# A change to a kernel

A Trainium2 kernel in raw Bass. Each change is traced through the code before it is run; then its result is given, and at the end why.

## The inputs

From the reference program:

~~~python
D_MODEL = 1024
BATCH = 1
SEQ = 1024
DEPTH = 1
HEAD_DIM = 64
ROPE_THETA = 10000.0
NORM_EPS = 1e-6
NEG_INF = -1e30
BIG = 1e4
NSA_HEADS = 8
NSA_KV_HEADS = 2
NSA_GROUP = NSA_HEADS // NSA_KV_HEADS
CMP_BLOCK = 32
CMP_STRIDE = 16
CMP_HIDDEN = 256
SLC_BLOCK = 64
SLC_TOPN = 8
SLC_LOCAL = 2
WINDOW = 512
NSA_QCHUNK = 64
DSA_HEADS = 8
IDX_HEADS = 4
IDX_DIM = 64
DSA_TOPK_MAX = 256
DSA_QCHUNK = 128
D_FF = -(-8 * D_MODEL // (3 * 256)) * 256
IN_SPLIT = (
    NSA_HEADS * HEAD_DIM,
    NSA_KV_HEADS * HEAD_DIM,
    NSA_KV_HEADS * HEAD_DIM,
    NSA_KV_HEADS * HEAD_DIM,
    NSA_KV_HEADS * HEAD_DIM,
    NSA_KV_HEADS * HEAD_DIM,
    NSA_KV_HEADS * HEAD_DIM,
    3 * NSA_HEADS,
    DSA_HEADS * HEAD_DIM,
    HEAD_DIM,
    HEAD_DIM,
    IDX_HEADS * IDX_DIM,
    IDX_DIM,
    IDX_HEADS,
    2 * D_MODEL,
)
D_IN = sum(IN_SPLIT)
kernel_name = 'hybrid_nsa_dsa_gated_block'
_drawn_inputs = setup_inputs
def setup_inputs(seed: int = 0) -> dict:
    key = jax.random.key(seed)
    ks = jax.random.split(key, 17)
    f32 = jnp.float32
    def w(k, shape, fan_in):
        return jax.random.normal(k, shape, f32) * fan_in ** -0.5
    def gain(k, shape):
        return 1.0 + 0.05 * jax.random.normal(k, shape, f32)
    return {
        'x': jax.random.normal(ks[0], (BATCH, SEQ, D_MODEL), f32),
        'norm_mix': gain(ks[1], (DEPTH, D_MODEL)),
        'w_in': w(ks[2], (DEPTH, D_MODEL, D_IN), D_MODEL),
        'cmp_pos_k': 0.1 * jax.random.normal(ks[3], (DEPTH, CMP_BLOCK, HEAD_DIM), f32),
        'cmp_w1_k': w(ks[4], (DEPTH, CMP_BLOCK * HEAD_DIM, CMP_HIDDEN), CMP_BLOCK * HEAD_DIM),
        'cmp_w2_k': w(ks[5], (DEPTH, CMP_HIDDEN, HEAD_DIM), CMP_HIDDEN),
        'cmp_pos_v': 0.1 * jax.random.normal(ks[6], (DEPTH, CMP_BLOCK, HEAD_DIM), f32),
        'cmp_w1_v': w(ks[7], (DEPTH, CMP_BLOCK * HEAD_DIM, CMP_HIDDEN), CMP_BLOCK * HEAD_DIM),
        'cmp_w2_v': w(ks[8], (DEPTH, CMP_HIDDEN, HEAD_DIM), CMP_HIDDEN),
        'w_branch_nsa': w(ks[9], (DEPTH, NSA_HEADS * HEAD_DIM, D_MODEL), NSA_HEADS * HEAD_DIM),
        'w_branch_dsa': w(ks[10], (DEPTH, DSA_HEADS * HEAD_DIM, D_MODEL), DSA_HEADS * HEAD_DIM),
        'w_out': w(ks[11], (DEPTH, D_MODEL, D_MODEL), D_MODEL),
        'norm_ffn': gain(ks[12], (DEPTH, D_MODEL)),
        'w_gate': w(ks[13], (DEPTH, D_MODEL, D_FF), D_MODEL),
        'w_up': w(ks[14], (DEPTH, D_MODEL, D_FF), D_MODEL),
        'w_down': w(ks[15], (DEPTH, D_FF, D_MODEL), D_FF),
        'norm_final': gain(ks[16], (D_MODEL,)),
    }
def setup_inputs(seed=0):
    import zlib
    import numpy as np
    out = dict(_drawn_inputs(seed))
    spreads = {}
    factors = {'norm_mix': 3.323, 'cmp_pos_k': 8.0, 'cmp_pos_v': 3.856, 'norm_ffn': 3.703}
    for name, (base, spread) in spreads.items():
        noise = np.random.default_rng([zlib.crc32(name.encode()), seed]).standard_normal(out[name].shape)
        drawn = base * np.exp(spread * noise) if base else spread * noise
        out[name] = __import__('jax').numpy.asarray(drawn.astype(out[name].dtype))
    for name, factor in factors.items():
        out[name] = (out[name] * factor).astype(out[name].dtype)
    return out
~~~

## The kernel

This version passes the check below. Parts that the changes do not touch are left out, as marked.

~~~python
from contextlib import ExitStack
import numpy as np
from concourse import mybir
F32 = mybir.dt.float32
F32R = mybir.dt.float32r
BF16 = mybir.dt.bfloat16
I32 = mybir.dt.int32
ALU = mybir.AluOpType
ACT = mybir.ActivationFunctionType
X = mybir.AxisListType.X
P = 128
HD = 64
NEG = -1e30
# ... lines 14 to 17 left out
def hybrid_block(nc, A, out, scratch):
    _, S, D = A["x"].shape
# ... lines 20 to 22 left out
    H, KV, G = 8, 2, 4
# ... lines 24 to 26 left out
    SLC, NSLC, TOPN = 64, S // 64, 8
# ... lines 28 to 46 left out
    def sb(stack, name, shape, dt=F32):
        return stack.enter_context(nc.sbuf_tensor(name, shape, dt))
# ... lines 49 to 65 left out
    v_slc = sb(mix, "v_slc", [P, NT, KV * HD])
    with ExitStack() as s:
        xsq = sb(s, "x_squares", [P, D])
    v_win = sb(mix, "v_win", [P, NT, KV * HD])
# ... lines 70 to 82 left out
    slcb = sb(mix, "slc_bias", [P, KV, S])
# ... lines 84 to 86 left out
    xTh = sb(one, "xTh", [P, KT, S], F32R)
    xTl = sb(one, "xTl", [P, KT, S], F32R)
    RAW, RING = 2, 4
    def ring_memory(stack, tag):
        raw = [sb(stack, f"{tag}_raw{n}", [P, 1024]) for n in range(RAW)]
        pairs = [[sb(stack, f"{tag}_{part}{n}", [P, 1024], F32R) for part in ("hi", "lo")] for n in range(RING)]
        return raw, [hi for hi, _ in pairs], [lo for _, lo in pairs]
    raw1, hi1, lo1 = ring_memory(one, "w1")
    zs = [sb(one, f"z{n}", [P, 512]) for n in range(2)]
    rot = sb(one, "rotated", [P, 512])
    ro = [sb(one, f"roped{n}", [P, 512]) for n in range(2)]
    blk = [sb(one, f"blocks{n}", [P, 8, P], F32R) for n in range(3)]
    kcvc = [sb(one, f"kcvc{n}", [P, 2 * P]) for n in range(3)]
    cosT = sb(one, "cosT", [P, NT, HD])
    sinT = sb(one, "sinT", [P, NT, HD])
    with ExitStack() as s:
        iqT = sb(s, "iqT", [P, IH, S], F32R)
        ikT = sb(s, "ikT", [P, 2, S], F32R)
    with ExitStack() as s:
        tq = [sb(s, f"turned{n}", [P, 8, P], F32R) for n in range(2)]
        gst = [sb(s, f"gate_out{n}", [P, 512]) for n in range(2)]
        tk_gt = sb(s, "above", [P, S])
        tk_eq = sb(s, "equal", [P, S])
        tk_cum = sb(s, "equal_so_far", [P, S])
    one.close()
    att = ExitStack()
    with ExitStack() as s:
        w2c = [sb(s, f"cmp_w2_{n}", [P, HH, 2, HD]) for n in "kv"]
        posc = [sb(s, f"cmp_pos_{n}", [P, CBLK]) for n in "kv"]
        xc = [sb(s, f"cmp_x_{n}", [P, JP, KV, 64]) for n in "kv"]
        hid_k = sb(s, "cmp_hid_k", [P, HH, KV * 64])
        hid_v = sb(s, "cmp_hid_v", [P, HH, KV, 2, 64])
    yTh, yTl, y_raw = {}, {}, {}
    for set_ in ("nsa", "dsa"):
        yTh[set_, 0] = sb(att, f"yTh0_{set_}", [P, KT // 2, HALF], F32R)
        yTl[set_, 0] = sb(att, f"yTl0_{set_}", [P, KT // 2, HALF], F32R)
        with ExitStack() as s:
            y_raw[set_] = sb(s, f"y_raw_{set_}", [P, KT // 2, HALF])
        yTl[set_, 1] = sb(att, f"yTl1_{set_}", [P, KT // 2, HALF], F32R)
    PT = 8
    with ExitStack() as s:
        pT = [sb(s, f"pT{n}", [P, 512]) for n in range(PT)]
    for set_ in ("nsa", "dsa"):
        yTh[set_, 1] = sb(att, f"yTh1_{set_}", [P, KT // 2, HALF], F32R)
    with ExitStack() as s:
        w1c = [sb(s, f"cmp_w1_{n}", [P, JP, HH * P]) for n in "kv"]
    kT = {a: sb(att, f"kT_{a}", [P, KV, 2, S], F32R) for a in ("win", "slc")}
    work = ExitStack()
    SR = 6
    s_sb = [sb(work, f"s{n}", [P, S]) for n in range(SR)]
# ... lines 137 to 143 stand in the diff
    r_wide = sb(work, "row_factors_wide", [P, H, HD])
    c_st = sb(work, "c_st", [P, 4, H])
    pg = sb(work, "p_group", [P, KV, 68])
    bs = sb(work, "blk_score", [P, KV, NSLC])
    rk = sb(work, "rank", [P, KV, NSLC])
# ... lines 149 to 155 stand in the diff
    sb(work, "skip_merged", [P, HALF + 2 * HALF])
# ... lines 157 to 163 stand in the diff
    NF = FT // 2
    late = ExitStack()
    raw2, hi2, lo2 = ring_memory(late, "w2")
    with ExitStack() as s:
        p1_odd = sb(s, "p1_odd", [P, 2, HALF])
        u2 = sb(s, "u2", [P, 2, HALF])
        u3 = sb(s, "u3", [P, 2, HALF])
        cg = {b: sb(s, f"gate_{b}", [P, HALF]) for b in ("22", "21")}
        a11_odd = sb(s, "a11_odd", [P, HALF])
        cg["12"] = sb(s, "gate_12", [P, HALF])
        cu = {b: sb(s, f"act_{b}", [P, HALF]) for b in ("22", "21", "12")}
        asum = {n: sb(s, f"act_sum{n}", [P, HALF]) for n in (1, 2, 4)}
    hrow = sb(late, "h", [P, NT, D])
    with ExitStack() as s:
        q1 = sb(s, "wd_11", [P, NF, HALF])
    bh = sb(late, "bh", [P, KT, HALF], F32R)
    bl = sb(late, "bl", [P, KT, HALF], F32R)
    with ExitStack() as s:
        act_raw = [sb(s, f"act_raw{n}", [P, HALF]) for n in range(6)]
    a1_odd = sb(late, "a1_odd", [P, 1024])
    a2_odd = sb(late, "a2_odd", [P, 1024])
    a21 = sb(late, "a21", [P, 1024])
    a22 = sb(late, "a22", [P, 1024])
    a11_even = sb(late, "a11_even", [P, HALF])
    p1_even = sb(late, "p1_even", [P, 2, HALF])
    with ExitStack() as s:
        ma = sb(s, "ma", [P, HALF])
        mb = sb(s, "mb", [P, HALF])
    ws = {n: sb(late, f"w_sum{n}", [P, 1024]) for n in (1, 2, 3)}
    with ExitStack() as s:
        gain2 = sb(s, "gain2", [P, D])
    with ExitStack() as s:
        u11_first = [sb(s, f"up_11_{n}", [P, HALF]) for n in range(2)]
    ws[4] = sb(late, "w_sum4", [P, 1024])
    with ExitStack() as s:
        mTh = sb(s, "mTh", [P, KT, S], F32R)
        mTl = sb(s, "mTl", [P, KT, S], F32R)
        squares = sb(s, "squares", [P, D])
        mf = [sb(s, f"merged{n}", [P, HALF]) for n in range(2)]
        gl = [sb(s, f"gates{n}", [P, 2, HALF]) for n in range(2)]
        xl = [gl[n][:, 0, :] for n in range(2)]
    with ExitStack() as s:
        q2 = sb(s, "wd_12", [P, NF, HALF])
        sb(s, "skip_wd", [P, HALF])
        q3 = sb(s, "wd_22", [P, NF, HALF])
    th, tl = {}, {}
    for b in ("T2", "T3", "T1", "T4", "B22"):
        th[b] = sb(late, f"{b}_hi", [P, KT // 2, HALF], F32R)
        tl[b] = sb(late, f"{b}_lo", [P, KT // 2, HALF], F32R)
    late.close()
# ... lines 214 to 462 left out
    bs_done, rank_done = sem("blk_score_done"), sem("rank_done")
    dve_seq, pool_seq = sem("dve_seq"), sem("pool_seq")
# ... lines 465 to 486 left out
    tt_ps, th_done, tl_done = sem("tt_ps"), sem("th"), sem("tl")
    a1_in, a2_in = [sem(f"a1_in{n}") for n in range(2)], [sem(f"a2_in{n}") for n in range(2)]
    a21_in, a22_in = sem("a21_in"), sem("a22_in")
    ws_done, wh_done, wl_done = sem("w_sums"), sem("wh"), sem("wl")
    f_ps, p1_done, s11_done, c11_done = sem("f_ps"), sem("p1_copied"), sem("silu_11"), sem("act_11")
    g11_done, u11_done, v_done = sem("gate_11"), sem("up_11"), sem("u2_and_p5")
    u2_done, u3_done = sem("u2"), sem("u3")
    c22_done, c21_done, c12_done = sem("c22"), sem("c21"), sem("c12")
    silu_done, prod_done, as_done = sem("silu"), sem("act"), sem("act_sums")
    st11 = [sem(f"stored_a11_{n}") for n in range(2)]
    st = {p_: sem(f"stored_p{p_}") for p_ in (2, 3, 4, 5, 6, 7)}
    ar_in = [sem(f"act_in{n}") for n in range(6)]
    q1_in, q2_in, q3_in = [sem(f"wd1_in{n}") for n in range(len(wd_pieces))], sem("wd2_in"), sem("wd3_in")
    ah_done, al_done, dh_done, dl_done, ds_done = sem("act_hi"), sem("act_lo"), sem("wd_hi"), sem("wd_lo"), sem("wd_sums")
    h_back = sem("h_back")
    k_ps, d_ps, d_done, out_ready, stored = sem("k_ps"), sem("d_ps"), sem("d_done"), sem("out_ready"), sem("stored")
    hg_done, half_ready, r_done = sem("half_by_gain"), sem("half_ready"), sem("row_factor")
    qD = {"nsa": scratch["q_nsa"], "dsa": scratch["q_dsa"]}
    kD = {"slc": scratch["k_slc"], "win": scratch["k_win"]}
    gD = scratch["gates"]
    hD, aD = scratch["h"], scratch["act"]
    for n in range(len(items1)):
        if n < NCH:
            ch, a = n // 4, n % 4
            w1.gone.append((w1.freed, 3 * ch + a + 1) if a < 3 else (z_ps, 8 * ch + 8))
        else:
            w1.gone.append((g_ps, 2 * (n - NCH) + 2))
    w2.gone = [(m_ps, m + 1) for m in m_last]
    frees = 0
    for n in range(2):
        w2.gone += [(w2.freed, frees + 1), (w2.freed, frees + 2), (w2.freed, frees + 3), (o_ps, NT * (n + 1))]
        frees += 3
    def u11(f):
        return u11_first[f] if f < 2 else cg["12"]
    def block_of(n):
        f, p_ = fseq[n]
        if p_ in (1, 2):
            return (a1 if p_ == 1 else a2)[f % 2]
        return a22 if p_ == 4 else ws[W_SUM[p_]]
    def tbank(g):
        b, j = tgroups[g]
        return (psA, psT)[j % 2][:, 0, :] if b == "B22" else (psA, psT)[g % 2][:, 2 + g // 2 % 2, :]
    def wd_of(name):
        return {"q1": q1, "q2": q2, "q3": q3}[name]
    def piece_of(k):
        return [n for n, (c, e) in enumerate(wd_pieces) if c <= k < e][0]
    sums_seq = [(q, k) for q, k in dseq if q in D_SUMS]
    sum_no = nth(sums_seq)
    block = ctx.enter_context(nc.Block())
    def tok(i):
        return slice(P * i, P * (i + 1))
    def heads(ap, n):
        return ap.rearrange("p (h d) -> p h d", h=n)
    N_CONST1 = 9
    N_CONST6 = N_CONST1 + 2 + 11
    def windows(eng, n, u, done):
        for g in range(KV):
            src = kcvcT[HD * g:HD * (g + 1), n, :].rearrange("p (c s) -> p s c", s=CSTR)
            for j in range(2):
                eng.tensor_tensor(
                    xc[n][HD * u:HD * (u + 1), 8 * j:8 * j + 8, g, 0:NW], src[:, u::2, j:j + NW],
                    posc[n][HD * g:HD * (g + 1), CSTR * j + u:CSTR * (j + 1):2].unsqueeze(2).to_broadcast([HD, 8, NW]),
                    ALU.add).then_inc(done, 1)
    def of_job(j):
        u, k, nk = jobs[j]
        return units[u], k, nk, nk * 2 * P
    def roped(q, col, w):
        return (kcvc[q % 3] if zsteps[q][0] == CMP and col == 0 else ro[q % 2])[:, col:col + w]
    @block.sync
    def _(sp):
        def load_x(i):
            if i >= XR:
                sp.wait_ge(xs_done, i - XR + 1)
            sp.dma_start(xr[i % XR][:], x_rows[i]).then_inc(x_in[i % XR], 16)
        load_x(0)
        w1.load(sp, 0)
        sp.dma_start(gain1[:], A["norm_mix"][0:1, :].to_broadcast([P, D])).then_inc(gain_in, 16)
        w1.load(sp, 1)
        load_x(1)
        load_x(2)
        load_x(3)
        sp.dma_start(cosT[:], A["rope_cos"].rearrange("(i p) d -> p i d", p=P)).then_inc(table_in, 16)
        sp.dma_start(sinT[:], A["rope_sin"].rearrange("(i p) d -> p i d", p=P)).then_inc(table_in, 16)
        w1.load(sp, 2)
        w1.load(sp, 3)
        load_x(4)
        load_x(5)
        w1.load(sp, 4)
        w1.load(sp, 5)
        load_x(6)
        load_x(7)
        def spill(q):
            c, i = zsteps[q]
            if c == IDX:
                return
            sp.wait_ge(zt_out, turned[q, 0] if c in (CMP, WKV) else turned[q, 1])
            n = spills[q] - 1
            t = tq[n % 2]
            if c in (QA, QB):
                dst, src = qD["nsa" if c == QA else "dsa"][i], t[:].rearrange("p b t -> p (b t)")
            else:
                dst, src = kD["slc" if c == CMP else "win"][:, :, tok(i)], t[:, 0:4, :]
            sp.dma_start(dst, src.bitcast(F32)).then_inc(spilled[n % 2], 16)
        for q in range(Z_STEPS + 4):
            if q < Z_STEPS:
                for n in load_at(q):
                    w1.load(sp, n)
            if q == Z_STEPS:
# ... lines 595 to 644 left out
        sp.wait_ge(bs_done, NT - TOPN // 2)
        sp.wait_ge(rank_done, NT - TOPN // 2)
# ... lines 647 to 658 left out
        sp.dma_start(gain2[:], A["norm_ffn"][0:1, :].to_broadcast([P, D])).then_inc(gain_in, 16)
# ... lines 660 to 757 left out
        for n in range(6, len(dseq)):
# ... lines 759 to 773 left out
            if n == H_AT + HT:
                sp.wait_ge(wl_done, NFS)
                sp.dma_start(gain2[:], A["norm_final"].rearrange("(a d) -> a d", a=1).to_broadcast([P, D]))\
# ... lines 777 to 795 left out
    def _(pool):
        total = [0]
        def made(ins):
            ins.then_inc(consts, 1)
            total[0] += 1
            pool.wait_ge(consts, total[0])
        def select(ap, keep, fill, first, per_row, pattern):
            made(pool.affine_select(out=ap, in_=ap, compare_op=keep, fill=fill, base=first,
                                    pattern=pattern, channel_multiplier=per_row))
        made(pool.memset(ident[:], 0.0))
        select(ident[:], ALU.not_equal, 1.0, 0, 1, [[-1, P]])
        made(pool.memset(causal[:], 0.0))
        select(causal[:, S - P:S], ALU.is_ge, NEG, 0, 1, [[-1, P]])
        made(pool.memset(winb[:], 0.0))
        select(winb[:, WIN:WIN + P], ALU.is_ge, NEG, 0, 1, [[-1, P]])
        select(winb[:, 0:P], ALU.is_gt, NEG, 0, -1, [[1, P]])
        made(pool.memset(cmpb[:], 0.0))
        select(cmpb[:], ALU.is_ge, NEG, 1 - CBLK, 1, [[P, NT], [-CSTR, 64]])
        def rope_cos(q):
            c, i = zsteps[q]
            pool.wait_ge(z_out, q + 1)
            if q == 0:
                pool.wait_ge(table_in, 32)
            if q >= 2:
                pool.wait_ge(bl_done, q - 1)
            if c == CMP and cmps[q] > 3:
                pool.wait_ge(zt_ps, turned[q - 3, 1])
            for col, n in ROPED[c]:
                w = n * HD
                last = nc.gpsimd.tensor_tensor(heads(roped(q, col, w), n), heads(zs[q % 2][:, col:col + w], n),
                                               cosT[:, i, :].unsqueeze(1).to_broadcast([P, n, HD]), ALU.mult)
            last.then_inc(cos_done, 1)
        for n in range(RING):
            w1.split_lo(pool, n)
        for q in range(Z_STEPS):
            front, behind = split_at(q)
            for n in front:
                w1.split_lo(pool, n)
            rope_cos(q)
            for n in behind:
                w1.split_lo(pool, n)
            if q == NT - 1:
                for n in (5, 6, 7):
                    w1.split_lo(pool, n)
        w1.split_lo(pool, NCH + 3)
        for g in range(G_STEPS):
            for n in w1.due(Z_STEPS + g, RING):
                w1.split_lo(pool, n)
        pool.wait_ge(g_ps, G_STEPS)
        pool.wait_ge(table_in, 16 * 6)
        pool.wait_ge(zt_out, len(turned))
        for n in range(2):
# ... lines 848 to 855 stand in the diff
            made(pool.memset(set_blk[:], BIG))
            select(set_blk[:], ALU.is_ge, NEG, 0, 1, [[P, NT], [-SLC, NSLC]])
            select(set_blk[:, :, 1:NSLC], ALU.is_gt, 0.0, 3 * SLC, -1, [[-P, NT], [SLC, NSLC - 1]])
            made(pool.memset(pg[:], 0.0))
            made(pool.memset(seen[:], 1.0))
            select(seen[:], ALU.is_ge, 0.0, 1 - CBLK, 1, [[0, 1]])
        seq = [0]
        def then(ins):
            ins.then_inc(pool_seq, 1)
            seq[0] += 1
            pool.wait_ge(pool_seq, seq[0])
        def block_scores(i):
            head = c_p[:].rearrange("p (a g) w -> p g a w", a=KV)
            then(nc.gpsimd.tensor_tensor(pg[:, :, 1:65], head[:, 0], head[:, 1], ALU.add))
            for g in range(2, G):
                then(nc.gpsimd.tensor_tensor(pg[:, :, 1:65], pg[:, :, 1:65], head[:, g], ALU.add))
            then(nc.gpsimd.tensor_tensor(bs[:], pg[:, :, 0:64:4], pg[:, :, 1:65:4], ALU.add))
            for k in (2, 3, 4):
                then(nc.gpsimd.tensor_tensor(bs[:], bs[:], pg[:, :, k:k + 64:4], ALU.add))
            then(nc.gpsimd.tensor_tensor(bs[:], bs[:], free_blk[:, i, :].unsqueeze(1).to_broadcast([P, KV, NSLC]), ALU.mult))
            nc.gpsimd.tensor_tensor(bs[:], bs[:], set_blk[:, i, :].unsqueeze(1).to_broadcast([P, KV, NSLC]), ALU.add)\
                .then_inc(bs_done, 1)
        def block_bias(i):
            n, w = 2 * (i + 1), P * (i + 1)
            pool.wait_ge(rank_done, i - TOPN // 2 + 1)
            pool.wait_ge(s_done, ND + 16 * i)
            for a in range(KV):
                last = nc.gpsimd.tensor_copy(slcb[:, a, 0:w].rearrange("p (j s) -> p j s", s=SLC),
                                      rk[:, a, 0:n].unsqueeze(2).to_broadcast([P, n, SLC]))
            then(last)
            for a in range(KV):
                last = nc.gpsimd.tensor_tensor(slcb[:, a, w - P:w], slcb[:, a, w - P:w], causal[:, S - P:S], ALU.add)
            last.then_inc(sb_done, 1)
        for u in range(STEPS6):
            if u in X_AT:
                n, r = X_AT.index(u) // 2, X_AT.index(u) % 2
                lows, wides = sum(1 for v in range(u) if y_of(v - 1)), sum(1 for v in range(u) if tile_of(v, R_LAG))
                if lows:
                    pool.wait_ge(yl_done, lows)
                if wides:
                    pool.wait_ge(wide_done, wides)
                windows(nc.gpsimd, n, r, (cx_k, cx_v)[n])
                pool.wait_ge((cx_k, cx_v)[n], 4 * (r + 1))
            if u == MASKS_AT:
                block_masks()
            i = cmp_tile(u, C_MAX)
            if i is not None:
                pool.wait_ge(cm_done, i + 1)
                nc.gpsimd.tensor_tensor(c_s[:], c_s[:], c_st[:, 0, :].unsqueeze(2).to_broadcast([P, H, 64]), ALU.subtract)\
                    .then_inc(cs_out, 1)
            i = cmp_tile(u, C_RECIP)
            if i is not None:
                pool.wait_ge(cr_done, i + 1)
                then(nc.gpsimd.tensor_tensor(c_p[:], c_p[:], c_st[:, 2, :].unsqueeze(2).to_broadcast([P, H, 64]), ALU.mult))
                nc.gpsimd.tensor_tensor(c_s[:], c_p[:], nsa_gate[:, i, 0:H].unsqueeze(2).to_broadcast([P, H, 64]), ALU.mult)\
                    .then_inc(cp_done, 1)
                if i >= TOPN // 2:
                    block_scores(i)
            i = cmp_tile(u - 2, C_RANK)
            if i is not None and i >= TOPN // 2:
                block_bias(i)
            if tile_of(u, R_LAG):
                a, i = tile_of(u, R_LAG)
                t = t6[a, i]
                r = psum_r[:, BR[a], i, :].unsqueeze(2).to_broadcast([P, H, HD])
# ... lines 921 to 925 left out
                else:
                    branch = 1 if a == "slc" else 2
                    gate = nsa_gate[:, i, H * branch:H * (branch + 1)].unsqueeze(2).to_broadcast([P, H, HD])
                    nc.gpsimd.tensor_tensor(r_wide[:], r, gate, ALU.mult).then_inc(wide_done, 1)
# ... lines 930 to 970 left out
        for n in range(len(dseq)):
# ... lines 972 to 976 left out
            if q == 6 and HALF_AT < k <= HALF_AT + HT:
# ... lines 978 to 980 left out
                nc.gpsimd.tensor_tensor(hrow[:, i, HALF:D], hrow[:, i, HALF:D], gain2[:, HALF:D], ALU.mult).then_inc(hg_done, 1)
    @block.scalar
    def _(act):
# ... lines 984 to 1020 left out
        def block_hi(q):
# ... lines 1022 to 1028 left out
            for col, b in KBLK[c]:
                last = a_.copy(t[:, b, :].rearrange("p (r d) -> p r d", r=2),
                               r[:, col:col + HD].unsqueeze(1).to_broadcast([P, 2, HD]))
# ... lines 1032 to 1117 left out
        for u in range(STEPS6):
            if u - 1 == CH_AT:
                act.wait_ge(t_ps, g6["ch", 0, 0] + 1)
                ps = psT[:, g6["ch", 0, 0] % 3, :].rearrange("p (n a g w) -> p n a g w", n=2, a=HH, g=KV)
                a_.activation(hid_k[:].rearrange("p a (g w) -> p a g w", g=KV), ps[:, 0], ACT.Gelu_apprx_tanh)
# ... lines 1123 to 1125 left out
            if u - 1 == CK_AT:
                act.wait_ge(t_ps, g6["ck", 0, 0] + 1)
                a_.copy(kcm[:, :, 0, :], psT[:, g6["ck", 0, 0] % 3, 0:P].rearrange("p (g w) -> p g w", g=KV))\
# ... lines 1129 to 1175 left out
            if i is not None:
                act.wait_ge(cs_out, i + 1)
                if i > TOPN // 2:
                    act.wait_ge(bs_done, i - TOPN // 2)
# ... lines 1180 to 1316 left out
    def _(pe):
# ... lines 1318 to 1470 left out
        for u in range(STEPS6):
# ... lines 1472 to 1522 left out
            if u == CK_AT:
# ... lines 1524 to 1528 left out
                for g in range(KV):
# ... lines 1530 to 1533 left out
            for g in range(KV):
# ... lines 1535 to 1680 left out
        last = 3
# ... lines 1682 to 1694 left out
    def _(dve):
        v_ = nc.vector
        seq = [0]
        def signal(ins):
            ins.then_inc(dve_seq, 1)
            seq[0] += 1
            return seq[0]
        def then(ins):
            ins.then_inc(dve_seq, 1)
            seq[0] += 1
            dve.wait_ge(dve_seq, seq[0])
        def rstd(st, c):
            then(v_.reciprocal(st[:, 3, c], st[:, 2, c]))
            then(v_.tensor_tensor(st[:, 4, c], st[:, 3, c], st[:, 3, c], ALU.mult))
            then(v_.tensor_tensor(st[:, 4, c], st[:, 4, c], st[:, 1, c], ALU.mult))
            then(v_.tensor_scalar(st[:, 4, c], st[:, 4, c], -0.5, 1.5, ALU.mult, ALU.add))
            then(v_.tensor_tensor(st[:, 3, c], st[:, 3, c], st[:, 4, c], ALU.mult))
        def x_scaled(i):
            c = slice(i, i + 1)
            dve.wait_ge(sq_done, i + 1)
            v_.tensor_scalar(stat[:, 1, c], stat[:, 0, c], 1.0 / D, EPS, ALU.mult, ALU.add).then_inc(var_done, 1)
# ... lines 1716 to 1722 left out
            v_.scalar_tensor_tensor(out=xs[i % 2][:], in0=xr[i % XR][:], scalar=stat[:, 3, c], in1=gain1[:],
                                    op0=ALU.mult, op1=ALU.mult).then_inc(xs_done, 1)
# ... lines 1725 to 1730 left out
        def rope(q):
# ... lines 1732 to 1743 left out
            for col, n in ROPED[c]:
                w = n * HD
                src, tmp = heads(z[:, col:col + w], n), heads(rot[:, col:col + w], n)
                for lo_, hi_ in ((0, HD // 2), (HD // 2, 0)):
                    sin = sinT[:, i, lo_:lo_ + HD // 2].unsqueeze(1).to_broadcast([P, n, HD // 2])
                    last = v_.tensor_tensor(tmp[:, :, lo_:lo_ + HD // 2], src[:, :, hi_:hi_ + HD // 2], sin, ALU.mult)
            then(last)
# ... lines 1751 to 1755 left out
        def block_lo(q):
# ... lines 1757 to 1763 left out
            for col, b in KBLK[c]:
                last = v_.tensor_tensor(t[:, b + 1, :].rearrange("p (r d) -> p r d", r=2),
                                        r[:, col:col + HD].unsqueeze(1).to_broadcast([P, 2, HD]),
                                        t[:, b, :].bitcast(F32).rearrange("p (r d) -> p r d", r=2), ALU.subtract)
            last.then_inc(bl_done, 1)
        def id_score(v):
            i, h = iunits[v]
            n = P * (i + 1)
            if v == 0:
                dve.wait_ge(consts, N_CONST1)
# ... lines 1774 to 1776 left out
            v_.scalar_tensor_tensor(out=score_of(i), in0=id_slot(v)[:, 0:n], scalar=iw[:, i, h:h + 1],
                                    in1=causal[:, S - n:S] if h == 0 else score_of(i),
                                    op0=ALU.mult, op1=ALU.add).then_inc(sc_done, 1)
# ... lines 1780 to 1795 left out
        def sign_bound():
            then(v_.tensor_scalar(bit_flip[:, R], count[:, R], float(TOPK), -1.0, ALU.is_lt, ALU.mult))
            then(v_.tensor_scalar(bit_try[:, R], bit_flip[:, R], 1 << 30, None, ALU.bitwise_xor))
        def bit_bound(bit):
            then(v_.tensor_scalar(bit_keep[:, R], count[:, R], float(TOPK), float(1 << bit), ALU.is_lt, ALU.mult))
            then(v_.scalar_tensor_tensor(out=bit_try[:, R], in0=bit_keep[:, R], scalar=(1 << bit) >> 1, in1=bit_try[:, R],
                                         op0=ALU.bitwise_or, op1=ALU.bitwise_xor))
        counted = []
        def one_count(n):
# ... lines 1805 to 1807 left out
            elif k >= 2:
                dve.wait_ge(dve_seq, counted[n - 2])
            threshold = 0.0 if bit == 31 else bit_try[:, k:k + 1].bitcast(F32)
            counted.append(signal(v_.tensor_scalar((tk_gt, tk_eq)[k % 2][:, 0:P * (TK[k] + 1)], score_of(TK[k]),
                                                   threshold, None, ALU.is_ge, ALU.add, accum_out=count[:, k:k + 1])))
            if k == NTK - 1:
                dve.wait_ge(dve_seq, counted[n])
                if bit == 31:
                    sign_bound()
                else:
                    bit_bound(bit)
        def selection():
            for n, i in enumerate(TK):
                w, t = P * (i + 1), bit_try[:, n:n + 1].bitcast(F32)
                v_.tensor_scalar(tk_gt[:, 0:w], score_of(i), t, None, ALU.is_gt, ALU.add, accum_out=count[:, n:n + 1])
                then(v_.tensor_scalar(tk_eq[:, 0:w], score_of(i), t, None, ALU.is_equal))
                v_.tensor_scalar(need[:, n:n + 1], count[:, n:n + 1], -1.0, float(TOPK), ALU.mult, ALU.add)
                then(v_.tensor_tensor_scan(tk_cum[:, 0:w], tk_eq[:, 0:w], tk_eq[:, 0:w], 0.0, ALU.add, ALU.max))
                then(v_.scalar_tensor_tensor(out=tk_eq[:, 0:w], in0=tk_cum[:, 0:w], scalar=need[:, n:n + 1],
                                             in1=tk_eq[:, 0:w], op0=ALU.is_le, op1=ALU.mult))
                then(v_.tensor_tensor(tk_gt[:, 0:w], tk_gt[:, 0:w], tk_eq[:, 0:w], ALU.add))
                last = v_.tensor_scalar(score_of(i), tk_gt[:, 0:w], 1.0, -NEG, ALU.subtract, ALU.mult)
                last.then_inc(tk_done, 1)
                dve.wait_ge(tk_done, n + 1)
        PASSES, IN_STEP, BEHIND_PAIR = 32 * NTK, {QB: 2, CMP: 4, WKV: 1, QA: 2}, {QB: 3, CMP: 6, WKV: 1, QA: 4}
        def some_counts(room):
            for n in range(len(counted), min(PASSES, len(counted) + room)):
                one_count(n)
        for q in range(NT, Z_STEPS + 1):
            if q < Z_STEPS:
                rope(q)
            if q > NT:
                block_lo(q - 1)
            if q < Z_STEPS and q not in PAIRED:
                c, i = zsteps[q]
                some_counts(BEHIND_PAIR[c] if i == 1 else 2 if i == NT - 1 else IN_STEP[c])
        some_counts(PASSES)
        selection()
        def cmp_bias(i, g):
            dve.wait_ge(t_ps, g6["cs", i, g] + 1)
            if i == 0 and g == 0:
                dve.wait_ge(consts, N_CONST6)
            part = psT[:, g6["cs", i, g] % 3, :].rearrange("p (h a w) -> p h a w", h=G, a=2)
            out = c_s[:, G * g:G * (g + 1), :]
            then(v_.tensor_tensor(out, part[:, :, 1, :], cmpb[:, i, :].unsqueeze(1).to_broadcast([P, G, 64]), ALU.add))
            v_.tensor_tensor(out, part[:, :, 0, :], out, ALU.add).then_inc(t_dve, 1)
        def cmp_max(i):
            dve.wait_ge(t_dve, dve_took["cs", i, 1])
            v_.tensor_reduce(c_st[:, 0, :], c_s[:], X, ALU.max).then_inc(cm_done, 1)
        def cmp_sum(i):
            dve.wait_ge(ce_done, i + 1)
            return signal(v_.tensor_reduce(c_st[:, 1, :], c_p[:], X, ALU.add))
        def cmp_recip(i):
            dve.wait_ge(dve_seq, c_summed[i])
            if i == 0:
                then(v_.reciprocal(c_st[:, 2, :], c_st[:, 1, :]))
                v_.tensor_scalar(c_st[:, 2, :], c_st[:, 2, :], seen[:, 0:1], None, ALU.mult).then_inc(cr_done, 1)
# ... lines 1865 to 1890 stand in the diff
            if a == "win":
                bias = winb[:, WIN + P - w:WIN + P]
            elif a == "slc" and 2 * (i + 1) > TOPN:
                bias = slcb[:, h // G, 0:w]
                dve.wait_ge(sb_done, i - TOPN // 2 + 1)
            elif a == "dsa" and i in sc_at:
                bias = score_of(i)
            else:
                bias = causal[:, S - w:S]
            dve.wait_ge(s_ps, u + 1)
            if u >= SR:
                dve.wait_ge(t_ps, g6["p", pair_jobs[u - SR], 0] + 1)
            v_.tensor_tensor_reduce(out=s_sb[u % SR][:, 0:w], in0=scores6(u), in1=bias, scale=-(HD ** -0.5),
                                    scalar=3e38, op0=ALU.add, op1=ALU.min,
                                    accum_out=nmax[:, BR[a], i, h:h + 1]).then_inc(s_done, 1)
        def row_factors(a, i):
            dve.wait_ge(p_done, units.index((a, i, H - 1)) + 1)
            v_.reciprocal(psum_r[:, BR[a], i, :], psum_p[:, BR[a], i, :]).then_inc(rows_done, 1)
        def scaled(a, i):
            t = t6[a, i]
            factors = psT[:, g6["r", a, i] % 3, :]
            dve.wait_ge(t_ps, g6["r", a, i] + 1)
            dve.wait_ge(acc_out, o6[a, i, 1] + 1)
            if a != "dsa":
                n = sums6[a, i]
                if n:
                    dve.wait_ge(y_done, n)
                v_.tensor_tensor(yt[:], factors, acc[t % 2][:], ALU.mult).then_inc(t_dve, 1)
            elif i < HT:
                y_free(dve, a, i)
                v_.tensor_tensor(y_of_tile(a, i)[:], factors, acc[t % 2][:], ALU.mult).then_inc(t_dve, 1)
            else:
                v_.tensor_tensor(y_late("dsa", i), heads(factors, 4), heads(acc[t % 2][:], 4), ALU.mult).then_inc(t_dve, 1)
        def cmp_out(i):
            dve.wait_ge(t_ps, g6["co", i, 0] + 1)
            y_free(dve, "slc", i)
            v_.tensor_copy(y_of_tile("slc", i)[:], psT[:, g6["co", i, 0] % 3, :]).then_inc(t_dve, 1)
        def chunks_lo(set_):
            for k in range(KT // 2):
                dve.wait_ge(yh_done, 2 * HT + chunks.index((set_, k)) + 1)
                v_.tensor_tensor(yTl[set_, 1][:, k, :], y_raw[set_][:, k, :], yTh[set_, 1][:, k, :].bitcast(F32), ALU.subtract)\
                    .then_inc(yc_lo, 1)
        def merged_lo(m):
            j, half = MSEQ[m]
            half = slice(HALF * half, HALF * (half + 1))
            dve.wait_ge(mh_done, m + 1)
            v_.tensor_tensor(mTl[:, j, half], mf[m % 2][:], mTh[:, j, half].bitcast(F32), ALU.subtract).then_inc(ml_done, 1)
        def merged(m):
            dve.wait_ge(m_ps, m + 1)
            dve.wait_ge(gl_in[m % 2], 32 * (m // 2 + 1))
            if m >= 1:
                dve.wait_ge(m_done, m)
            v_.tensor_tensor(ma[:], psA[:, 2 * (m % 2), :], gl[m % 2][:, 0, :], ALU.mult)
            then(v_.tensor_tensor(mb[:], psA[:, 2 * (m % 2) + 1, :], gl[m % 2][:, 1, :], ALU.mult))
            if m >= 2:
                dve.wait_ge(mh_done, m - 1)
                dve.wait_ge(ml_done, m - 1)
# ... lines 1948 to 1954 stand in the diff
                dve.wait_ge(ck_hi, 1)
                bank = psT[:, g6["ck", 0, 0] % 3, :]
                v_.tensor_tensor(kcm[:, :, 1, :], bank[:, 0:P].rearrange("p (g w) -> p g w", g=KV),
                                 kcm[:, :, 0, :].bitcast(F32), ALU.subtract)
                for g in range(KV):
                    for r in range(2):
                        rows = slice(HD * r, HD * (r + 1))
                        last = v_.tensor_copy(vbd[rows, g, HD * r:HD * (r + 1)], bank[rows, P + HD * g:P + HD * (g + 1)])
                last.then_inc(t_dve, 1)
            for g in range(KV):
                if cmp_tile(u, C_BIAS + g) is not None:
                    cmp_bias(cmp_tile(u, C_BIAS + g), g)
            if cmp_tile(u - 1, C_OUT) is not None:
                cmp_out(cmp_tile(u - 1, C_OUT))
            if tile_of(u, F_LAG):
                scaled(*tile_of(u, F_LAG))
            if at(u)[0]:
                unit_scores(u)
            for j in jobs_at[u]:
                (a, i, h), k, nk, w = of_job(j)
                if by_act(("p", j, 0)):
                    continue
                dve.wait_ge(t_ps, g6["p", j, 0] + 1)
                if j >= PT:
                    dve.wait_ge(pj_done, j - PT + 1)
                v_.tensor_copy(pT[j % PT][:, 0:w], psT[:, g6["p", j, 0] % 3, 0:w]).then_inc(t_dve, 1)
            if cmp_tile(u, C_MAX) is not None:
                cmp_max(cmp_tile(u, C_MAX))
            if cmp_tile(u, C_SUM) is not None:
                c_summed[cmp_tile(u, C_SUM)] = cmp_sum(cmp_tile(u, C_SUM))
            if cmp_tile(u, C_RECIP) is not None:
# ... lines 1986 to 1995 stand in the diff
            a, i, h = at(u - 2)
            if a and h == H - 1:
                row_factors(a, i)
            if u == M_AT[0] + 1:
                merged(0)
            for set_, first in CHUNK_AT.items():
                if u == first:
                    chunks_lo(set_)
        for m in range(1, M_STEPS):
            merged(m)
        merged_lo(M_STEPS - 1)
        def rooted(r, c, n, squares_done):
            dve.wait_ge(hq_done, squares_done)
            v_.tensor_scalar(hstat[:, r, 1, c], hstat[:, r, 0, c], 1.0 / D, EPS, ALU.mult, ALU.add).then_inc(hv_done, 1)
            dve.wait_ge(hv_done, n)
            dve.wait_ge(hd_done, n)
            rstd(hstat[:, r], c)
        def normed(i):
            dve.wait_ge(h_stored[i % HT], 16 * (i // HT + 1))
            v_.scalar_tensor_tensor(out=hrow[:, i, :], in0=hrow[:, i, :], scalar=hstat[:, 0, 3, i:i + 1], in1=gain2[:],
                                    op0=ALU.mult, op1=ALU.mult).then_inc(hn_done, 1)
        def h_lo(i):
            for g in range(2):
                n = 2 * i + g
                dve.wait_ge(hh_done, n + 1)
                v_.tensor_tensor(bl[:, 4 * g:4 * g + 4, tok(i)], psT[:, n % 4, :].rearrange("p (k t) -> p k t", k=4),
                                 bh[:, 4 * g:4 * g + 4, tok(i)].bitcast(F32), ALU.subtract).then_inc(hl_done, 1)
        def row_differences(j):
            a_, b_ = hrow[:, j, :], hrow[:, HT + j, :]
            dve.wait_ge(hn_done, HT + j + 1)
            dve.wait_ge(ht_ps, 2 * (j + 1))
            v_.tensor_tensor(a_[:, 0:512], b_[:, 0:512], a_[:, 0:512], ALU.subtract)
            v_.tensor_tensor(b_[:, 0:512], b_[:, 512:1024], b_[:, 0:512], ALU.subtract).then_inc(r1_done, 1)
        def weight_sum(f, n):
            A_, B_ = a1[f % 2], a2[f % 2]
            if f >= 1:
                dve.wait_ge(ws_done, 4 * f)
                dve.wait_ge(wl_done, fat[f - 1, {1: 5, 2: 6, 3: 7, 4: 3}[n]] + 1)
            elif n == 4:
                dve.wait_ge(hn_done, NT)
                dve.wait_ge(c11_done, 2)
            if n == 1:
                dve.wait_ge(a21_in, 32 * (f + 1))
                dve.wait_ge(a22_in, 32 * (f + 1))
                ins = v_.tensor_tensor(ws[1][:], a21[:], a22[:], ALU.add)
            elif n == 2:
                dve.wait_ge(a1_in[f % 2], 32 * (f // 2 + 1))
                dve.wait_ge(ws_done, 4 * f + 1)
                ins = v_.tensor_tensor(ws[2][:], ws[1][:], A_[:], ALU.subtract)
            elif n == 3:
                ins = v_.tensor_tensor(ws[3][:], A_[:], a21[:], ALU.subtract)
            else:
                dve.wait_ge(a2_in[f % 2], 32 * (f // 2 + 1))
                dve.wait_ge(ws_done, 4 * f + 2)
                ins = v_.tensor_tensor(ws[4][:], B_[:], ws[2][:], ALU.subtract)
            ins.then_inc(ws_done, 1)
        def act_product(f, b):
# ... lines 2053 to 2055 left out
            v_.tensor_tensor(cu[b][:], cg[b][:], cu[b][:], ALU.mult).then_inc(prod_done, 1)
        def act_first(f):
            dve.wait_ge(s11_done, f + 1)
            dve.wait_ge(u11_done, f + 1)
            v_.tensor_tensor(a11[f % 2][:], a11[f % 2][:], u11(f)[:], ALU.mult).then_inc(c11_done, 1)
# ... lines 2061 to 2077 left out
        def scaled_out(i):
            v_.scalar_tensor_tensor(out=hrow[:, i, :], in0=hrow[:, i, :], scalar=hstat[:, 1, 3, i:i + 1],
                                    in1=gain2[:], op0=ALU.mult, op1=ALU.mult).then_inc(out_ready, 1)
# ... lines 2081 to 2219 left out
        then(v_.tensor_scalar(hstat[:, 0, 1, later], hstat[:, 0, 0, later], 1.0 / D, EPS, ALU.mult, ALU.add))
# ... lines 2221 to 2224 left out
        def variance(b):
            c = slice(HT + b, HT + b + 1)
            dve.wait_ge(hq_done, 2 * NT + b + 1)
            v_.scalar_tensor_tensor(out=hstat[:, 1, 1, c], in0=hstat[:, 1, 0, c], scalar=1.0 / D, in1=hstat[:, 0, 1, c],
                                    op0=ALU.mult, op1=ALU.add).then_inc(hv_done, 1)
        def last_rstd(b):
# ... lines 2231 to 2233 left out
            then(v_.reciprocal(st[:, 3, c], st[:, 2, c]))
            then(v_.tensor_tensor(st[:, 4, c], st[:, 3, c], st[:, 3, c], ALU.mult))
            then(v_.tensor_tensor(st[:, 4, c], st[:, 4, c], st[:, 1, c], ALU.mult))
            then(v_.tensor_scalar(st[:, 4, c], st[:, 4, c], -0.5, 1.5, ALU.mult, ALU.add))
            v_.tensor_tensor(st[:, 3, c], st[:, 3, c], st[:, 4, c], ALU.mult).then_inc(r_done, 1)
            dve.wait_ge(r_done, b + 1)
        def half_out(b):
            i = HT + b
            v_.scalar_tensor_tensor(out=hrow[:, i, 0:HALF], in0=hrow[:, i, 0:HALF], scalar=hstat[:, 1, 3, i:i + 1],
                                    in1=gain2[:, 0:HALF], op0=ALU.mult, op1=ALU.mult).then_inc(out_ready, 1)
# ... lines 2244 to 2277 left out
~~~

## The check

Each version is built for the chip and then run in the instruction-level simulator with its race detector on. The run must end, and the outputs must be finite and agree with the reference within bounds. A version can fail by a data race, a semaphore race, a deadlock, NaN or inf, wrong values, a read of memory that it has not written, or a refusal by the build. The simulator fills memory that was never written with NaN and refuses most reads of bytes that still belong to an earlier tile. The race detector takes semaphore waits and drains, with what follows from them, as order. Queue order serves between TensorE's matmuls and transposes, except in the row-tile case below; on another engine it does not order a compute instruction's write after an earlier compute instruction's read, whatever the distance. It also counts as data races, when nothing orders them, two engines on one PSUM bank and 32-partition quadrant, reads included; two matmuls from different row tiles of one tiling mode into one bank and quadrant; and two Pool instructions in which different Q7 cores both read or both write the same 16 partitions, the cores being counted from each operand's start partition. A wait on an engine's compute instruction covers its earlier compute instructions. Most reads of SBUF or PSUM bytes last written under another tensor's name are refused, padding included.

## Change 1, to the kernel above

~~~diff
--- before.py
+++ after.py
@@ -137,7 +137,10 @@
     qt = [sb(work, f"q{n}", [P, H, P], F32R) for n in range(2)]
     kcm = sb(work, "k_cmp", [P, KV, 2, 64], F32R)
     vbd = sb(work, "v_cmp", [P, KV, P])
-    cmp_b = sb(work, "cmp_equal", [P, KV, NSLC, NSLC])
+    top8 = sb(work, "blk_top8", [P, KV, TOPN])
+    n_above = sb(work, "blk_count_above", [P, KV])
+    above, equal, nth_eq, below = (sb(work, f"blk_{n}", [P, KV, NSLC]) for n in ("above", "equal", "nth_equal", "below"))
+    sb(work, "skip_blk", [P, KV * NSLC * NSLC - KV * (TOPN + 1 + 4 * NSLC)])
     ya = [sb(work, f"ya{n}", [P, H * HD]) for n in range(2)]
     acc = [sb(work, f"acc{n}", [P, H * HD]) for n in range(2)]
     yt = sb(work, "ytmp", [P, H * HD])
@@ -149,7 +152,7 @@
     free_blk = sb(work, "blk_free", [P, NT, NSLC])
     set_blk = sb(work, "blk_set", [P, NT, NSLC])
     seen = sb(work, "row_sees_window", [P, 1])
-    lower = sb(work, "lower_index", [P, NSLC, NSLC])
+    sb(work, "skip_index", [P, NSLC * NSLC])
     nmax = sb(work, "nmax", [P, 3, NT, H])
     psum_p = sb(work, "psum_p", [P, 3, NT, H])
     psum_r = sb(work, "psum_r", [P, 3, NT, H])
@@ -157,7 +160,6 @@
     c_s = sb(work, "c_s", [P, H, 64])
     c_p = sb(work, "c_p", [P, H, 64])
     c_pT = sb(work, "c_pT", [P, 4, P])
-    cmp_a = sb(work, "cmp_above", [P, KV, NSLC, NSLC])
     work.close()
     att.close()
     mix.close()
@@ -848,8 +850,6 @@
             made(pool.memset(xc[n][:, :, :, NW:64], 0.0))
         def block_masks():
             pool.wait_ge(tk_done, len(TK))
-            made(pool.memset(lower[:], 1.0))
-            select(lower[:], ALU.is_gt, 0.0, 0, 0, [[1, NSLC], [-1, NSLC]])
             made(pool.memset(free_blk[:], 1.0))
             select(free_blk[:], ALU.is_ge, 0.0, -2 * SLC, 1, [[P, NT], [-SLC, NSLC]])
             made(pool.memset(free_blk[:, :, 0:1], 0.0))
@@ -1865,26 +1865,28 @@
             else:
                 dve.wait_ge(cp_done, i)
                 v_.reciprocal(c_st[:, 2, :], c_st[:, 1, :]).then_inc(cr_done, 1)
-        def block_compare(i):
+        def block_top(i):
             dve.wait_ge(bs_done, i - TOPN // 2 + 1)
             for a in range(KV):
-                other = bs[:, a, :].unsqueeze(1).to_broadcast([P, NSLC, NSLC])
-                own = bs[:, a, :].unsqueeze(2).to_broadcast([P, NSLC, NSLC])
-                v_.tensor_tensor(cmp_a[:, a], other, own, ALU.is_gt)
-                last = v_.tensor_tensor(cmp_b[:, a], other, own, ALU.is_equal)
+                last = v_.max(out=top8[:, a, :], in_=bs[:, a, :])
             return signal(last)
-        def block_tied(i):
-            dve.wait_ge(dve_seq, compared[i])
+        def block_marked(i):
+            dve.wait_ge(dve_seq, topped[i])
+            least = top8[:, :, TOPN - 1:TOPN].to_broadcast([P, KV, NSLC])
+            v_.tensor_tensor(equal[:], bs[:], least, ALU.is_equal)
+            v_.tensor_tensor(below[:], bs[:], least, ALU.is_lt)
+            then(v_.tensor_tensor(above[:], bs[:], least, ALU.is_gt))
+            then(v_.tensor_reduce(n_above[:], above[:], X, ALU.add))
             for a in range(KV):
-                last = v_.tensor_tensor(cmp_b[:, a], cmp_b[:, a], lower[:], ALU.mult)
-            then(last)
-            return signal(v_.tensor_tensor(cmp_a[:], cmp_a[:], cmp_b[:], ALU.add))
+                last = v_.tensor_tensor_scan(nth_eq[:, a, :], equal[:, a, :], equal[:, a, :], n_above[:, a:a + 1], ALU.add, ALU.max)
+            return signal(last)
         def block_ranked(i):
-            dve.wait_ge(dve_seq, compared[i])
+            dve.wait_ge(dve_seq, marked[i])
             if i > TOPN // 2:
                 dve.wait_ge(sb_done, i - TOPN // 2)
-            then(v_.tensor_reduce(rk[:], cmp_a[:], X, ALU.add))
-            v_.tensor_scalar(rk[:], rk[:], TOPN - 0.5, NEG, ALU.is_gt, ALU.mult).then_inc(rank_done, 1)
+            then(v_.scalar_tensor_tensor(out=equal[:], in0=nth_eq[:], scalar=TOPN + 0.5, in1=equal[:], op0=ALU.is_gt, op1=ALU.mult))
+            then(v_.tensor_tensor(below[:], below[:], equal[:], ALU.add))
+            v_.tensor_scalar(rk[:], below[:], NEG, None, ALU.mult).then_inc(rank_done, 1)
         def unit_scores(u):
             a, i, h = at(u)
             w = P * keys_of(a, i)[1]
@@ -1948,7 +1950,7 @@
             v_.tensor_tensor(mf[m % 2][:], ma[:], mb[:], ALU.add).then_inc(m_done, 1)
             if m >= 1:
                 merged_lo(m - 1)
-        c_summed, compared = {}, {}
+        c_summed, topped, marked = {}, {}, {}
         for u in range(STEPS6):
             if u - 1 == CK_AT:
                 then(v_.memset(vbd[:], 0.0))
@@ -1986,10 +1988,10 @@
                 cmp_recip(cmp_tile(u, C_RECIP))
             i = cmp_tile(u, C_RANK)
             if i is not None and i >= TOPN // 2:
-                compared[i] = block_compare(i)
+                topped[i] = block_top(i)
             i = cmp_tile(u - 1, C_RANK)
             if i is not None and i >= TOPN // 2:
-                compared[i] = block_tied(i)
+                marked[i] = block_marked(i)
             i = cmp_tile(u - 2, C_RANK)
             if i is not None and i >= TOPN // 2:
                 block_ranked(i)
~~~

### Trace

1. The diff hunk by hunk.
 - Hunk 1: `cmp_b` gives way to `top8`, `n_above`, `above`, `equal`, `nth_eq`, `below` and an unused `skip_blk`.
 - Hunk 2: `lower` becomes the unused `skip_index`.
 - Hunk 3: `cmp_a`, the last tensor of `work`, goes.
 - Hunk 4: `block_masks` loses the `made(memset)` and the `select` of `lower`, both on semaphore `consts`.
 - Hunk 5: `block_compare`/`block_tied` become `block_top`/`block_marked`, and `block_ranked` is rewritten. Besides the tensors of hunks 1 to 3, its buffers are `bs` and `rk`; semaphores are `bs_done`, `dve_seq`, `sb_done`, `rank_done`.
 - Hunks 6 and 7: dictionaries `topped` and `marked` with their call sites.

2. Space. `cmp_b` held 2*16*16 = 512 floats, 2048 bytes. The new names hold 16 + 2 + 4*32 = 146 floats, and `skip_blk` holds 512 - 2*(8+1+64) = 366. The sum is 512 floats, equal before padding. `n_above` is 8 bytes, so an allocator that rounds each tensor might move later tensors by a few bytes; its rounding is not printed. `skip_index` is 256 floats, as `lower` was. Dropping `cmp_a` frees 2048 bytes at the end of `work`. Space cannot run out unless rounding exceeds 2048 bytes, which seven small tensors do not approach.

3. Names. Does any printed reader of `lower`, `cmp_a` or `cmp_b` remain? `lower` and `cmp_b` were read in `block_tied`, `cmp_a` in `block_tied` and `block_ranked`, and all of these are replaced. No printed line still names them.

4. Hunk 4 and `consts`. Each `made` does `ins.then_inc(consts, 1)`, and `select` calls `made`, so each adds one. The first count, made before the projections, is:
 - `ident`: memset and select, 2
 - `causal`: 2
 - `winb`: memset and two selects, 3
 - `cmpb`: 2

 That is 9, matching `N_CONST1 = 9`. The loop `for n in range(2)` around `made(pool.memset(xc[n][:, :, :, NW:64], 0.0))` adds 2, giving 11.

5. `block_masks` before the change:
 - `lower`: memset and select, 2
 - `free_blk`: memset, select, memset of column 0, 3
 - `set_blk`: memset and two selects, 3
 - `pg`: 1
 - `seen`: memset and select, 2

 The sum is 11, so `consts` reaches 9 + 2 + 11 = 22. That is exactly `N_CONST6 = N_CONST1 + 2 + 11`. After the change `block_masks` makes 9 increments, and `consts` stands at 20.

6. Is the constant changed too? The line `N_CONST6 = N_CONST1 + 2 + 11` is printed outside the diff. The hunk offsets agree: hunk 4 starts at 848 in the old file and 850 in the new, and removes two lines, so hunk 5 starts at 1865 in both. No unshown edit fits between them that would alter the constant. It stays at 22.

7. Who waits for 22? In `cmp_bias`, `if i == 0 and g == 0: dve.wait_ge(consts, N_CONST6)`. DVE reaches it on the first compressed tile, after the wait on `t_ps`. With `consts` at 20, it needs two more increments.

8. Could a later `made`, in the left-out Pool lines, supply them? Pool's loop next meets `i = cmp_tile(u, C_MAX)` with `pool.wait_ge(cm_done, i + 1)`, for i = 0 `cm_done >= 1`. That increment comes from DVE's `cmp_max(0)`, which stands behind `cmp_bias(0, 0)` on the DVE queue. So Pool stops there and cannot reach a `made` beyond that point. The old count was met exactly by the printed 22 increments, so the passing code needed no unseen source before the wait. Nor does the diff add any increment of `consts` elsewhere. DVE waits for ever, Pool waits on `cm_done`, and other engines follow.

9. Could the build refuse an operand first? `v_.max` reads 16 fp32 elements of `bs[:, a, :]` in SBUF and writes 8 to `top8[:, a, :]`; VectorE has eight comparators for this (Max8). The scan takes two SBUF tensors and a `[P, 1]` fp32 initial value in `n_above[:, a:a + 1]`, all on the same start partition. The existing scan has a constant start; the Trainium skill describes pointer scalars as per-partition values, and names a pointer scalar of `tensor_tensor_scan` among the operands that the back end checks. The broadcast of `top8[:, :, 7:8]` to `[P, 2, 16]` is a step of 0 on a read. The `scalar_tensor_tensor` and `tensor_scalar` forms match printed uses. No refusal is seen.

10. Arithmetic of the selection. `least` is the eighth largest. `n_above` is the number strictly greater, at most 7. The scan gives max(state + equal, equal), starting at `n_above`, so an equal entry carries its place among the chosen, in index order. Places above 8.5 are marked, `below` adds entries less than `least`, and `rk` is 0 or -1e30. With all 16 equal, `n_above` is 0 and places 9 to 16 are masked. The old count `rank > 7.5` chose the same blocks.

11. Ordering inside DVE. `block_marked` waits for `topped[i]`, which covers both `max` calls. The three comparisons end in a `then`, so `above` is complete before the reduce, and the reduce has a `then` before the scans. `block_ranked` waits for `marked[i]`, then uses `then` twice. `rk` is still guarded against Pool by `dve.wait_ge(sb_done, i - TOPN // 2)`. All chains hold.

12. Does `block_marked(i)` read `bs` later than before, while Pool's `block_scores(i + 1)` may write it? The old code read `bs` only in step u; the new one also in u + 1. Pool needs `cr_done` at i + 2 before it starts tile i + 1. The final wait on `dve_seq` in `block_marked` completes those reads if `cmp_recip(i + 1)` lies later on the DVE queue. The step spacing in `cmp_tile` and `C_RECIP` is left out, so this stays undecided, and execution does not get there.

13. Ranking. The missing two counts of `consts` are certain on every schedule, and are met at the first compressed tile, before any use of the new rank code. The forecast is a deadlock: DVE held at `consts >= 22` while the semaphore can reach only 20.

Verdict before the run: it deadlocks (chance of passing: 2 in 100).

### Result

The version deadlocked.

~~~text
DeadlockException: Deadlock detected!
simulate(): machine quiescent with 26 timeline(s) still parked — deadlock:
  core 0 I-1426: parked on SemWait { wait: SyncWait { sync_type: semaphore, id: 158, ant_name: Some("cmp_max"), wait_mode: sem_ge_imm, wait_value: Some(1), wait_reg: None }, receive_overhead_ns: 35 }
  core 0 I-16667: parked on SemWait { wait: SyncWait { sync_type: semaphore, id: 110, ant_name: Some("consts"), wait_mode: sem_ge_imm, wait_value: Some(22), wait_reg: None }, receive_overhead_ns: 7 }
  core 0 I-299: parked on SemWait { wait: SyncWait { sync_type: semaphore, id: 152, ant_name: Some("s_ps"), wait_mode: sem_ge_imm, wait_value: Some(64), wait_reg: None }, receive_overhead_ns: 0 }
  core 0 I-3134: parked on SemWait { wait: SyncWait { sync_type: semaphore, id: 153, ant_name: Some("s_done"), wait_mode: sem_ge_imm, wait_value: Some(58), wait_reg: None }, receive_overhead_ns: 8 }
  core 0 I-8217: parked on SemWait { wait: SyncWait { sync_type: semaphore, id: 157, ant_name: Some("t_dve"), wait_mode: sem_ge_imm, wait_value: Some(37), wait_reg: None }, receive_overhead_ns: 29 }
[cut]
~~~

## Trying a fix

Steps 5 to 8 found it: DVE's park on `consts` at 22 is `N_CONST6`, and the one on `cmp_max` at 1 is likely Pool's `cm_done` wait. Removing two `lower` increments left 20, so the expected count must fall to match; the printed message is cut.

~~~diff
--- before.py
+++ after.py
@@ -541,5 +541,5 @@
         return ap.rearrange("p (h d) -> p h d", h=n)
     N_CONST1 = 9
-    N_CONST6 = N_CONST1 + 2 + 11
+    N_CONST6 = N_CONST1 + 2 + 9
     def windows(eng, n, u, done):
         for g in range(KV):
~~~

The target becomes 20, the exact sum of 9, 2 and 9, so `cmp_bias(0, 0)` still waits for every mask. The rank code now runs for the first time. Its main risk is step 12: `block_marked(i)` reads `bs` one step later, and `cmp_recip(i + 1)` must follow it on DVE. Likely the tile spacing gives that room, because `block_ranked(i)` already had to precede the next tile's comparisons. A pass is expected. Chance of passing: 86 in 100.

The patched version passed the check.

The pass confirms that 20 increments satisfy the lowered wait and that the rank code, which the failing run never reached, is free of races in the simulator; a chip run was not made. The patch cures the fault and gives up nothing: the wait still covers the last `seen` select, and no order is added. The forecast's remark on tile spacing was a guess at left-out lines, marked as likely: its reason puts `block_ranked(i)` before the next tile's comparisons at `C_RANK`, which does not place `cmp_recip(i + 1)`.

## Why change 1 failed

A wait for at least a count is never met when all the increments that can come before it add up to less. Before the change the two `lower` instructions made the sum exact, with nothing to spare. A chip would hang as well: the Trainium skill's page "Debugging Trainium Hangs" lists an unsatisfiable semaphore wait as a cause; this was not run there.

The trace in hindsight. The forecast was right. Steps 4, 5 and 7 decided it. The park on `cmp_max` at 1 fits Pool's wait on `cm_done`, which step 8 named as the other half of the stop; the line that names that semaphore is left out. Step 6 is right that the constant was unchanged, but its argument is unsound: the line of `N_CONST6` stands before hunk 4, so the offsets of hunks 4 and 5 say nothing about it, and replacing a single line would shift no offset anyway. What shows it is that no hunk of the diff touches that line. Step 8 leaned on left-out Pool lines adding nothing before the wait, which the deadlock settles. Step 12 stayed open because `cmp_tile` and `C_RECIP` are left out; the failing run never reached that code, but the patched version carries the same rank code and passed with the race detector on. The operand forms of step 9 and the arithmetic of step 10 are likewise in the patched version.

To carry over. When a change removes or adds instructions that increment a semaphore, recount, for each wait on that semaphore, the increments that can come before it, and compare the sum with the value that the wait uses, even where that value is defined far from the edited lines.
